# A change to a kernel

A Trainium2 kernel in raw Bass. Each change is traced through the code before it is run; then its result is given, and at the end why.

## The inputs

From the reference program:

~~~python
D_MODEL = 1024
BATCH = 1
SEQ = 2048
DEPTH = 1
HEAD_DIM = 64
ATTN_WIDTH = D_MODEL // 2
N_HEADS = ATTN_WIDTH // HEAD_DIM
N_KV_HEADS = 2
KV_GROUP = N_HEADS // N_KV_HEADS
KV_WIDTH = N_KV_HEADS * HEAD_DIM
WINDOW = 128
ATTN_BLOCK = 128
ROPE_THETA = 10000.0
NEG_INF = -1e30
LRU_WIDTH = D_MODEL - ATTN_WIDTH
LRU_BLOCKS = 8
LRU_BLOCK_DIM = LRU_WIDTH // LRU_BLOCKS
CONV_WIDTH = 4
LRU_C = 8.0
MIX_WIDTH = ATTN_WIDTH + LRU_WIDTH
IN_WIDTH = ATTN_WIDTH + 2 * KV_WIDTH + 2 * LRU_WIDTH
N_EXPERTS = 64
TOP_K = 8
N_GROUPS = 8
TOPK_GROUPS = 4
D_EXPERT = D_MODEL // 4
ROUTED_SCALE = 2.5
MOE_BLOCK = 128
ALPHA = (2.0 * DEPTH) ** 0.25
BETA = (8.0 * DEPTH) ** -0.25
NORM_EPS = 1e-5
kernel_name = "hymba_swa_rglru_moe_deepnorm"
_drawn_inputs = setup_inputs
def setup_inputs(seed: int = 0) -> dict:
    key = jax.random.key(seed)
    ks = jax.random.split(key, 32)
    L = DEPTH
    f32 = jnp.float32
    def nrm(k, shape, scale):
        return jax.random.normal(k, shape, f32) * scale
    u = jax.random.uniform(ks[8], (L, LRU_WIDTH), f32, minval=0.9, maxval=0.999)
    s = u ** (1.0 / LRU_C)
    lam = jnp.log(s) - jnp.log1p(-s)
    return {
        "x": nrm(ks[0], (BATCH, SEQ, D_MODEL), 1.0),
        "w_in": nrm(ks[1], (L, D_MODEL, IN_WIDTH), D_MODEL ** -0.5),
        "conv_w": nrm(ks[2], (L, CONV_WIDTH, LRU_WIDTH), CONV_WIDTH ** -0.5),
        "conv_b": nrm(ks[3], (L, LRU_WIDTH), 0.02),
        "w_rg": nrm(ks[4], (L, LRU_BLOCKS, LRU_BLOCK_DIM, LRU_BLOCK_DIM), LRU_BLOCK_DIM ** -0.5),
        "b_rg": nrm(ks[5], (L, LRU_WIDTH), 0.02),
        "w_ig": nrm(ks[6], (L, LRU_BLOCKS, LRU_BLOCK_DIM, LRU_BLOCK_DIM), LRU_BLOCK_DIM ** -0.5),
        "b_ig": nrm(ks[7], (L, LRU_WIDTH), 0.02),
        "lam": lam,
        "sinks": nrm(ks[9], (L, N_HEADS), 0.5),
        "g_attn": 1.0 + nrm(ks[10], (L, ATTN_WIDTH), 0.02),
        "g_lru": 1.0 + nrm(ks[11], (L, LRU_WIDTH), 0.02),
        "w_out": nrm(ks[12], (L, MIX_WIDTH, D_MODEL), MIX_WIDTH ** -0.5 * BETA),
        "ln1_g": 1.0 + nrm(ks[13], (L, D_MODEL), 0.02),
        "ln1_b": nrm(ks[14], (L, D_MODEL), 0.02),
        "w_router": nrm(ks[15], (L, D_MODEL, N_EXPERTS), D_MODEL ** -0.5),
        "e_bias": nrm(ks[16], (L, N_EXPERTS), 0.01),
        "w_gate": nrm(ks[17], (L, N_EXPERTS, D_MODEL, D_EXPERT), D_MODEL ** -0.5),
        "w_up": nrm(ks[18], (L, N_EXPERTS, D_MODEL, D_EXPERT), D_MODEL ** -0.5),
        "w_down": nrm(ks[19], (L, N_EXPERTS, D_EXPERT, D_MODEL), D_EXPERT ** -0.5 * BETA),
        "ws_gate": nrm(ks[20], (L, D_MODEL, D_EXPERT), D_MODEL ** -0.5),
        "ws_up": nrm(ks[21], (L, D_MODEL, D_EXPERT), D_MODEL ** -0.5),
        "ws_down": nrm(ks[22], (L, D_EXPERT, D_MODEL), D_EXPERT ** -0.5 * BETA),
        "ln2_g": 1.0 + nrm(ks[23], (L, D_MODEL), 0.02),
        "ln2_b": nrm(ks[24], (L, D_MODEL), 0.02),
    }
def setup_inputs(seed=0):
    import zlib
    import numpy as np
    out = dict(_drawn_inputs(seed))
    spreads = {}
    factors = {'b_rg': 4.924, 'b_ig': 4.215, 'sinks': 4.88, 'ln2_g': 2.912, 'ln2_b': 2.849}
    for name, (base, spread) in spreads.items():
        noise = np.random.default_rng([zlib.crc32(name.encode()), seed]).standard_normal(out[name].shape)
        drawn = base * np.exp(spread * noise) if base else spread * noise
        out[name] = __import__('jax').numpy.asarray(drawn.astype(out[name].dtype))
    for name, factor in factors.items():
        out[name] = (out[name] * factor).astype(out[name].dtype)
    return out
~~~

## The kernel

This version passes the check below. Parts that the changes do not touch are left out, as marked.

~~~python
from contextlib import ExitStack
import numpy as np
import concourse.bass as bass
from concourse import mybir
P = 128
D = 1024
SEQ = 2048
TILES = SEQ // P
KC = D // P
HD = 64
HEADS = 8
KVH = 2
# ... lines 13 to 18 left out
GROUP = 4
GT = GROUP * P
GROUPS = TILES // GROUP
EXPERTS = 64
TOP_K = 8
EGROUPS = 8
EG_SIZE = EXPERTS // EGROUPS
TOPK_GROUPS = 4
# ... lines 27 to 33 stand in the diff
NEG = -1e30
LRU_C = 8.0
W_SLOTS = 2
AHEAD = 4
EARLY = 8
HT_AHEAD = 6
TURN = 2
BUNCH = 8
WO_EARLY = 2
WORDS = BLOCKS + AHEAD
NEXT_BIT, RANK_BIT, FIRST_BIT = 6, 12, 19
F = mybir.dt.float32
FR = mybir.dt.float32r
I32 = mybir.dt.int32
# ... lines 48 to 51 left out
def carry_wait(eng, passed):
    eng.sem_inc(passed, 1)
# ... lines 54 to 57 left out
        self.done = sem(name + "_done")
# ... lines 59 to 73 left out
    return bass.AP(tensor=ap.tensor, offset=ap.offset, ap=pairs)
# ... lines 75 to 84 left out
        def sb(name, shape, dt=F):
            return ctx.enter_context(nc.sbuf_tensor(name, shape, dt))
        def sem(name):
            spent.append(nc.alloc_semaphore(name=name))
            return spent[-1]
# ... lines 90 to 101 left out
        rows = sb("rows", [(TAPS + 5) * LC, P])
# ... lines 103 to 106 left out
        sp = sb("sp", [P, 8, LC])
# ... lines 108 to 122 left out
        mx, nm, ds, es, den, dtot, rden = (small[:, i, :] for i in range(7))
# ... lines 124 to 187 left out
        xhi_s = sem("xhi_s")
# ... lines 189 to 192 left out
        x_in = [sem(f"x_in{i}") for i in range(GROUP)]
# ... lines 194 to 379 left out
            def evac_x(t, g):
                u = T["x", t, g]
                u.wait_full(act)
                nc.scalar.activation(xT[0][:, :, t * P:(t + 1) * P], u.tile[:], ACT.Copy).then_inc(xhi_s, 1)
# ... lines 384 to 556 left out
            def low_x(t, g):
                u = T["x", t, g]
                dve.wait_ge(xhi_s, GROUP * g + t + 1)
                at = slice(t * P, (t + 1) * P)
                nc.vector.tensor_tensor(xT[1][:, :, at], u.tile[:], xT[0][:, :, at], ALU.subtract).then_inc(u.bank.done, 1)
# ... lines 562 to 880 left out
            def turn_x(t, g):
                u = T["x", t, g]
                pe.wait_ge(x_in[t], 16 * (g + 1))
                u.wait_free(pe)
                for k in range(KC):
                    m = nc.tensor.transpose(u.tile[:, k, :], x_tile(t, g)[:, k * P:(k + 1) * P], ident[:])
                m.then_inc(u.bank.full, 1)
# ... lines 888 to 966 left out
        self.n, self.turn, self.slot = turn * 2 + k, turn + k // 2, k % 2
    def next(self):
        return Step(self.turn, 1) if self.slot == 0 else Step(self.turn, 2)
    def wait(self, eng, sem, behind=0, per=1, of=None):
# ... lines 971 to 974 left out
    def wait_slot(self, eng, sems, behind=0, per=1):
# ... lines 976 to 992 left out
    last = steps // 2 - 1
# ... lines 994 to 996 left out
def loads_ahead(eng, steps, load, store, last_store=None):
# ... lines 998 to 1002 left out
    turn = steps // 2 - 2
# ... lines 1004 to 1006 left out
def output_and_route(nc, passed, x, w_out, ln1_g, ln1_b, w_router, e_bias, ident, before_h, mixed, ssa, ssl,
# ... lines 1008 to 1010 left out
    HALF = KC // 2
    used_up = []
    routes = [(t, 2) for t in range(0, TILES, 2)]
    with ExitStack() as ctx:
        def sb(name, shape, dt=F):
            return ctx.enter_context(nc.sbuf_tensor(name, shape, dt))
        def ps(name, shape):
            return ctx.enter_context(nc.psum_tensor(name, shape, F))
        def sem(name):
            used_up.append(nc.alloc_semaphore(name=name))
            return used_up[-1]
        wo = wo_view(raw_gu)
        wr = sb("wrouter", [P, KC, EXPERTS])
        before = sb("before", [P, EGROUPS, EGROUPS])
# ... lines 1025 to 1057 left out
        wrow = [sb(f"wrow{i}", [P, 2, EXPERTS]) for i in range(2)]
# ... lines 1059 to 1088 left out
        def _(sp):
# ... lines 1090 to 1093 left out
            def load_x(n):
                if n >= 2:
                    sp.wait_ge(z1_s, n - 1)
# ... lines 1097 to 1103 stand in the diff
            def store_hT(n):
                sp.wait_ge(hT_s, n + 1)
                sp.dma_start(hT_d[n], hT[n % 2][:]).then_inc(hT_out[n % 2], 16)
# ... lines 1107 to 1114 stand in the diff
                sp.dma_start(mT[n][:], hT_d[n]).then_inc(first_in[n], 16)
            load_x(0)
# ... lines 1117 to 1214 left out
        def _(dve):
# ... lines 1216 to 1281 left out
            def allowed(r):
# ... lines 1283 to 1288 left out
                for i in range(w):
                    last = nc.vector.max(top[:, i, :], msel[:, i, :])
                link(last)
                for i in range(w):
                    last = nc.vector.match_replace(out=rep[:, i, :], in_to_replace=top[:, i, :], in_values=msel[:, i, :],
                                                   imm_value=4 * NEG)
                link(last)
            def weights(r):
                t, w = routes[r]
                link(nc.vector.tensor_tensor(mask[:, t:t + w, :], rep[:, 0:w, :], msel[:, 0:w, :], ALU.not_equal))
                for i in range(w):
                    link(nc.vector.tensor_tensor(cum[:, t + i + 1, :], cum[:, t + i, :], mask[:, t + i, :], ALU.add))
                nc.vector.tensor_tensor(wts[:, 0:w, :], sc[r % 2][:, 0:w, :], mask[:, t:t + w, :], ALU.mult).then_inc(used_s, 1)
                dve.wait_ge(used_s, r + 1)
# ... lines 1303 to 1309 stand in the diff
                dve.wait_ge(hi_s, c + 1)
                nc.vector.tensor_tensor(s_lo[:, 2 * c:2 * c + 2, :], raw_gu[:, 1, 2 * c:2 * c + 2, :], s_hi[:, 2 * c:2 * c + 2, :],
                                        ALU.subtract).then_inc(lo_s, 1)
            def feature_low():
                dve.wait_ge(fhi_s, 1)
                nc.vector.tensor_tensor(mT_lo[0][:], mT[0][:], mT_hi[0][:], ALU.subtract).then_inc(flo_s, 1)
            for c in range(WO_EARLY, KC):
                dve.wait_ge(wohi_s, c + 1)
                nc.vector.tensor_tensor(wo_lo[:, c, :], wo[:, c, :], wo_hi[:, c, :], ALU.subtract).then_inc(wolo_s, 1)
# ... lines 1319 to 1352 left out
        def _(pe):
# ... lines 1354 to 1424 left out
            turn(TILES - 1)
            shared_gate_up(0, (2,))
# ... lines 1427 to 1433 stand in the diff
    hT, hT_hi, hT_lo, away, split, guhi_s, gulo_s, loaded = first_weights
    DONE = 2
    DISPATCHED = (0, 2, 3, 3, 3, 3, 2, 0)
    RING = 3
    with ExitStack() as ctx:
        def sb(name, shape, dt=F):
            return ctx.enter_context(nc.sbuf_tensor(name, shape, dt))
        def ps(name, shape):
            return ctx.enter_context(nc.psum_tensor(name, shape, F))
        def sem(name):
            return ctx.enter_context(nc.semaphore(name))
# ... lines 1445 to 1472 left out
        be = sb("be", [P, 4, 2])
# ... lines 1474 to 1482 left out
        zeros = out[0]
# ... lines 1484 to 1499 left out
        pads_out = sem("pads_out")
# ... lines 1501 to 1503 left out
        h_in = [sem(f"h4_in{i}") for i in range(2)]
# ... lines 1505 to 1517 left out
        idx_s = sem("idx_s")
# ... lines 1519 to 1527 left out
        def _(sp):
# ... lines 1529 to 1533 left out
            def load_h(n):
# ... lines 1535 to 1541 stand in the diff
            load_hT(2)
            load_hT(3)
# ... lines 1544 to 1551 stand in the diff
            prefetch_first(sp)
            for n in range(EARLY):
# ... lines 1554 to 1558 left out
                if n == EARLY - 3:
                    sp.wait_ge(gu_s, EARLY)
# ... lines 1561 to 1567 stand in the diff
            for k in range(2):
                pool.wait_ge(row_out[k], 16 * TILES // 2)
                pool.wait_ge(hT_out[k], 16 * TILES // 2)
                pool.wait_ge(kept_out[k], 16 * (TILES - EARLY) // 2)
            nc.gpsimd.memset(zeros[:], 0.0).then_inc(zeroed, 1)
# ... lines 1573 to 1585 stand in the diff
            def high(n):
# ... lines 1587 to 1589 left out
                nc.scalar.activation(hT_hi[n % 2][:], hT[n % 2][:], ACT.Copy).then_inc(hThi_s, 1)
# ... lines 1591 to 1600 left out
            def places(n):
                if compared(n):
                    act.wait_ge(away_s, n // 3 + 1)
                else:
# ... lines 1605 to 1609 left out
                    for k in range(TOP_K):
                        last = nc.scalar.activation(away[n % 2][:, k, :], iota[:, 0:P], ACT.Abs, scale=-1.0, bias=dpf[:, n, k:k + 1])
                    last.then_inc(abs_s, 1)
# ... lines 1613 to 1617 left out
                else:
                    nc.scalar.activation(OP[n % RING][:], away[n % 2][:], ACT.Relu, scale=token[:, TILES + n:TILES + n + 1],
# ... lines 1620 to 1626 stand in the diff
            for n in range(EARLY):
# ... lines 1628 to 1632 left out
                if n == EARLY - 2:
                    act.wait_ge(gu_s, EARLY)
                    act.wait_ge(disp_s, TILES)
                    act.wait_ge(loaded[0], 16)
# ... lines 1637 to 1646 left out
        def _(dve):
# ... lines 1648 to 1706 left out
            def indices():
                dve.wait_ge(disp_s, TILES + 1)
                link(nc.vector.tensor_scalar(none[:], psD[:, 0:BLOCKS], 0.0, blockno[:, 0:1], ALU.is_equal, ALU.mult))
                link(nc.vector.tensor_scalar(some[:], psD[:, 0:BLOCKS], -1.0, float(SEQ), ALU.mult, ALU.add))
# ... lines 1711 to 1716 stand in the diff
                link(nc.vector.tensor_scalar(last_block[:, 0:1], bend[:, EXPERTS - 1:EXPERTS], -1.0, None, ALU.add))
# ... lines 1718 to 1798 left out
        def _(pe):
# ... lines 1800 to 1862 left out
            for n in range(1, EARLY):
# ... lines 1864 to 1870 left out
                if n == EARLY - 2:
                    nc.tensor.matmul(psD[:, 0:BLOCKS], zr[:, 0:P], zr[:], start=False, stop=True, skip_group_check=True).then_inc(disp_s, 1)
# ... lines 1873 to 1882 stand in the diff
            return ctx.enter_context(nc.sbuf_tensor(name, shape, dt))
        def ps(name, shape):
            return ctx.enter_context(nc.psum_tensor(name, shape, F))
        def sem(name):
            return ctx.enter_context(nc.semaphore(name))
        HALF = KC // 2
        gu_hi, gu_lo = gu[:, :, 0], gu[:, :, 1]
        sb("gap5", [P, 112])
        d_hi = sb("d_hi", [P, 2, FE // P, D], FR)
# ... lines 1892 to 1911 stand in the diff
        gu_s = sem("gu5_s")
# ... lines 1913 to 1925 left out
        def within(v, low, high):
            return nc.s_assert_within(v, low, high, skip_runtime_bounds_check_because="the table's fields have these ranges")
# ... lines 1928 to 1935 stand in the diff
                return within((self.word >> RANK_BIT) & (2 * EXPERTS - 1), 1, EXPERTS)
            def slot(self):
                return within((self.word >> RANK_BIT) & 1, 0, 1)
# ... lines 1939 to 1973 left out
        def _(sp):
            with sp.Fori(0, EXPERTS // W_SLOTS - 1) as i:
                for s in range(W_SLOTS):
                    e = i * W_SLOTS + W_SLOTS + s
                    before = sp.value_load(table[0:1, bass.ds(e + WORDS, 1)], min_val=0, max_val=EXPERTS)
                    for w, sm, dst in ((w_gate, gate_in, wgu[:, s, :, 0:FE]), (w_up, up_in, wgu[:, s, :, FE:]),
# ... lines 1980 to 1982 left out
                        else:
                            sp.wait_ge(gulo_s, 2 * before)
# ... lines 1985 to 1991 stand in the diff
                carry_wait(sp, passed)
                sp.wait_ge(gulo_s, 2 * before)
                carry_wait(sp, passed)
                prefetch(sp)
            for sm in (gate_in, up_in, down_in):
# ... lines 1997 to 2021 stand in the diff
                    pool.wait_ge(added[1 - k], (s.turn + k) * 16)
                    carry_wait(pool, passed)
                    nc.gpsimd.indirect_dma_start(out=acc, out_offset=bass.IndirectOffsetOnAxis(ap=si[k][:, 0:1], axis=0),
# ... lines 2025 to 2045 stand in the diff
                act.wait_ge(up_in, e * 16 + 16)
                if before is not None:
# ... lines 2048 to 2050 left out
            def split_down(entry, before):
                e = entry.next()
                act.wait_ge(down_in, e * 16 + 16)
# ... lines 2054 to 2057 left out
            def silu(nth, slot, products):
                act.wait_ge(gu_s, nth)
                if products is not None:
                    act.wait_ge(H_s, products)
                nc.scalar.activation(sg[:], psG[slot][:, 0:FE], ACT.Silu).then_inc(silu_s, 1)
# ... lines 2063 to 2069 stand in the diff
                nexts = entries(act, i * TURN + 1, TURN + 1)
# ... lines 2071 to 2090 stand in the diff
            pieces = list(parts(0, 1))
            def split_first(n):
                dve.wait_ge(*((dhi_s, 1) if n == 2 else (guhi_s, n + 1)))
                carry_wait(dve, passed)
                low(n, *pieces[n])
            def split(entry, n):
                raw = within(entry.next() & 1, 0, 1)
                src, hi, lo = list(parts(raw, 1 - entry.slot()))[n]
                if n == 2:
                    dve.wait_ge(dhi_s, entry.rank() + 1)
                else:
# ... lines 2102 to 2111 stand in the diff
                if not isinstance(nth, int):
# ... lines 2113 to 2128 stand in the diff
            when_first(dve, block1, lambda: split(block1, 1))
            def body(i):
                nexts = entries(dve, i * TURN + 1, TURN + 1)
                for n, s, k in steps(i):
# ... lines 2133 to 2143 stand in the diff
                    nc.vector.tensor_copy(y[k][:, 512:], psY[:, 1, :]).then_inc(y_s[1], 1)
                    when_first(dve, nexts[n + 1], lambda: split(nexts[n + 1], 1))
                    when_first(dve, nexts[n], lambda: split(nexts[n], 2))
# ... lines 2147 to 2159 stand in the diff
                w = entry.slot()
                carry_wait(pe, passed)
                for n, right in enumerate((gu_hi, gu_lo)):
                    for c in range(KC):
                        nc.tensor.matmul(psG[slot][:], xT_hi[slot][:, c, :],
# ... lines 2165 to 2172 stand in the diff
                    m = nc.tensor.matmul(psG[slot][:], xT_lo[slot][:, c, :],
                                         gu_hi[:, bass.ds(w, 1), c, :].rearrange("p a n -> p (a n)"),
                                         start=False, stop=(c == KC - 1))
                m.then_inc(gu_s, 1)
            def turn_H(slot):
                for c in range(2):
# ... lines 2179 to 2199 stand in the diff
                    w, r = words[n].slot(), words[n].rank()
                    gate_up_low(s.n + 2, 1 - k, words[n + 1])
# ... lines 2202 to 2204 left out
                    carry_wait(pe, passed)
                    s.wait(pe, HThi_s)
                    carry_wait(pe, passed)
                    for h in range(2):
                        for part, (left, right) in enumerate(((HT_hi, d_hi), (HT_hi, d_lo), (HT_lo, d_hi))):
                            if h == 0 and part == 2:
                                s.wait(pe, HTlo_s)
                                carry_wait(pe, passed)
# ... lines 2213 to 2217 left out
                    gate_up_high(s.n + 3, k, words[n + 2])
                    pe.wait_ge(H_s, s.n + 2)
# ... lines 2220 to 2230 stand in the diff
    if i < 4:
        return raw_gu[:, 1, 2 * i:2 * i + 2, :].rearrange("p a b -> p (a b)").rearrange("p (k n) -> p k n", k=KC)
    return raw_d[:, 1, i - 4, :].rearrange("p (k n) -> p k n", k=KC)
def share_and_norm(nc, passed, ident, ln2_g, ln2_b, hT_d, acc, out, raw_gu, raw_d, shared_in, hT_in, n_turns, added):
    LATE = TILES - EARLY
    with ExitStack() as ctx:
        def sb(name, shape, dt=F):
            return ctx.enter_context(nc.sbuf_tensor(name, shape, dt))
        def ps(name, shape):
            return ctx.enter_context(nc.psum_tensor(name, shape, F))
        def sem(name):
            return ctx.enter_context(nc.semaphore(name))
# ... lines 2243 to 2588 left out
def decoder_layer(nc, x, w_in, conv_w, conv_b, w_rg, b_rg, w_ig, b_ig, lam, sinks, g_attn, g_lru, w_out,
                  ln1_g, ln1_b, w_router, e_bias, w_gate, w_up, w_down, ws_gate, ws_up, ws_down, ln2_g, ln2_b,
# ... lines 2591 to 2597 stand in the diff
        def sb(name, shape, dt=F):
            return ctx.enter_context(nc.sbuf_tensor(name, shape, dt))
        ident = sb("ident", [P, P])
        ssa = sb("ssa", [P, TILES])
        ssl = sb("ssl", [P, TILES])
        idx = sb("idx", [P, WORDS], I32)
        table = sb("table", [1, WORDS + W_SLOTS + EXPERTS], I32)
        n_turns = sb("n_turns", [1, 1], I32)
        passed = ctx.enter_context(nc.semaphore("passed"))
# ... lines 2607 to 2619 left out
        raw_gu = sb("raw_gu", [P, W_SLOTS, KC, 2 * FE])
        raw_d = sb("raw_d", [P, W_SLOTS, FE // P, D])
# ... lines 2622 to 2626 left out
        wo_hi, wo_lo = (out_weights.enter_context(nc.sbuf_tensor(n, [P, KC, D], FR, side="right")) for n in ("wo_hi", "wo_lo"))
# ... lines 2628 to 2630 left out
        loaded = [ctx.enter_context(nc.semaphore(n)) for n in ("gate_in", "up_in", "down_in")]
# ... lines 2632 to 2634 left out
        added = [ctx.enter_context(nc.semaphore(f"added{i}")) for i in range(2)]
        row_out = [ctx.enter_context(nc.semaphore(f"row_out{i}")) for i in range(2)]
        hT_out = [ctx.enter_context(nc.semaphore(f"hT_out{i}")) for i in range(2)]
        wt_out = [ctx.enter_context(nc.semaphore(f"wt_out{i}")) for i in range(2)]
        shared_hi_s = ctx.enter_context(nc.semaphore("ahead_hi_s"))
        shared_lo_s = ctx.enter_context(nc.semaphore("ahead_lo_s"))
        first_in = [ctx.enter_context(nc.semaphore(f"first_in{i}")) for i in range(2)]
        shared_gu_s = ctx.enter_context(nc.semaphore("shared_gu_s"))
        def prefetch_shared(eng):
            load_expert(eng, *(w.unsqueeze(1) for w in (ws_gate, ws_up, ws_down)), 0, 1, raw_gu, raw_d, [shared_in] * 3)
        def prefetch_shared_again(eng):
            load_expert(eng, *(w.unsqueeze(1) for w in (ws_gate, ws_up, ws_down)), 0, 0, raw_gu, raw_d, [shared_in] * 3)
        def prefetch_hT(eng):
# ... lines 2648 to 2658 stand in the diff
            def sbr(name, shape):
                return routing.enter_context(nc.sbuf_tensor(name, shape, F))
            s_hi = routing.enter_context(nc.sbuf_tensor("s_hi", [P, KC, 2 * FE], FR))
            mask = sbr("mask", [P, TILES, EXPERTS])
            cum = sbr("cum", [P, TILES + 1, EXPERTS])
            dpf = sbr("dpf", [P, TILES, TOP_K])
            dbf = sbr("dbf", [P, TILES, TOP_K])
            consts = (sbr("trif", [P, P]), sbr("iota", [P, BLOCKS]), sbr("token", [P, 2 * TILES]), sbr("blockno", [P, 2]))
            psG0 = routing.enter_context(nc.psum_tensor("psG0", [P, 2 * FE], F))
            psO = routing.enter_context(nc.psum_tensor("psO", [P, 2, 512], F))
            ahead = (s_hi, raw_gu_lo[:, 1], [psG0[:], psO[:, 0, :]], psO, shared_in, shared_hi_s, shared_lo_s, first_in, shared_gu_s)
            def load_consts(eng):
                trif, iota, token, blockno = consts
                eng.dma_start(trif[:], tri_h[:, 0, :]).then_inc(place_in, 16)
                eng.dma_start(iota[:], bcast(iota_h, 0, P)).then_inc(place_in, 16)
                with nc.allow_non_contiguous_dma("small constants"):
                    eng.dma_start(token[:], token_h).then_inc(place_in, 16)
                    eng.dma_start(blockno[:], blockno_h).then_inc(place_in, 16)
            spent = output_and_route(nc, passed, x, w_out, ln1_g, ln1_b, w_router, e_bias, ident, before_h, mixed,
# ... lines 2678 to 2686 stand in the diff
                gu = sbu("gu_split", [P, 2, 2, KC, 2 * FE], FR, "right")
            with ExitStack() as under:
                hT4 = [sbu(f"hT4_{i}", [P, KC, P], F, "right") for i in range(2)]
                hT4_hi = [sbu(f"hT4_hi{i}", [P, KC, P], FR, "right") for i in range(2)]
                hT4_lo = [sbu(f"hT4_lo{i}", [P, KC, P], FR, "right") for i in range(2)]
                away4 = [sbu(f"away4_{i}", [P, TOP_K, P], F, "right") for i in range(2)]
            first_split = ExitStack()
            first_split.enter_context(nc.sbuf_tensor("held_half", [P, 2, KC, 2 * FE], FR, side="right"))
# ... lines 2695 to 2708 stand in the diff
        share_and_norm(nc, passed, ident, ln2_g, ln2_b, hT_d, acc, out, raw_gu, raw_d, shared_in, hT_in, n_turns, added)
# ... lines 2710 to 2740 left out
    consts = shape_constants()
# ... lines 2742 to 2752 left out
~~~

## The check

Each version is built for the chip and then run in the instruction-level simulator with its race detector on. The run must end, and the outputs must be finite and agree with the reference within bounds. A version can fail by a data race, a semaphore race, a deadlock, NaN or inf, wrong values, a read of memory that it has not written, or a refusal by the build. The simulator fills memory that was never written with NaN and refuses most reads of bytes that still belong to an earlier tile.

## Change 1, to the kernel above

~~~diff
--- before.py
+++ after.py
@@ -27,7 +27,10 @@
 FE = 256
 ROUTED_SCALE = 2.5
 BLOCKS = SEQ * TOP_K // P + EXPERTS
-ROW_W = D + EXPERTS
+QUADS = 4
+QP = P // QUADS
+PIECE = (D + EXPERTS) // QUADS
+WIDE = PIECE + EXPERTS // QUADS
 ROWS = SEQ + P
 ALPHA = 2.0 ** 0.25
 EPS = 1e-5
@@ -1097,7 +1100,7 @@
                 sp.dma_start(xt[n % 2][:], x[0, n * P:(n + 1) * P, :]).then_inc(xt_in[n % 2], 16)
             def store_h(n):
                 sp.wait_ge(h_s, n + 1)
-                sp.dma_start(htab[n * P:(n + 1) * P, 0:D], h[n % 2][:]).then_inc(row_out[n % 2], 16)
+                sp.dma_start(htab[n * P:(n + 1) * P, :, 0:D // QUADS], h[n % 2][:].rearrange("p (a w) -> p a w", a=QUADS)).then_inc(row_out[n % 2], 16)
             def store_kept(n):
                 sp.wait_ge(kept_s, n - EARLY + 1)
                 sp.dma_start(acc[n * P:(n + 1) * P, :], kept[:]).then_inc(kept_out[n % 2], 16)
@@ -1107,8 +1110,9 @@
             def store_weights(r):
                 t, w = routes[r]
                 sp.wait_ge(wt_s, r + 1)
-                sp.dma_start(htab[t * P:(t + w) * P, D:ROW_W].rearrange("(t p) e -> p t e", p=P),
-                             wrow[r % 2][:, 0:w, :]).then_inc(wt_out[r % 2], 16)
+                for i in range(w):
+                    sp.dma_start(htab[(t + i) * P:(t + i + 1) * P, :, D // QUADS:PIECE],
+                                 wrow[r % 2][:, i, :].rearrange("p (a e) -> p a e", a=QUADS)).then_inc(wt_out[r % 2], 16)
             def load_feature(n):
                 sp.wait_ge(mlo_s, TILES - 1 + n)
                 sp.wait_ge(hT_out[n], 16)
@@ -1303,7 +1307,7 @@
                 link(nc.vector.tensor_reduce(wsum[:, 0:w], wts[:, 0:w, :], AX.X, ALU.add))
                 link(nc.vector.reciprocal(wrec[:, 0:w], wsum[:, 0:w]))
                 if r >= 2:
-                    dve.wait_ge(wt_out[r % 2], 16 * (r // 2))
+                    dve.wait_ge(wt_out[r % 2], 32 * (r // 2))
                 nc.vector.scalar_tensor_tensor(out=wrow[r % 2][:, 0:w, :], in0=wts[:, 0:w, :], scalar=ROUTED_SCALE,
                                                in1=bcast(wrec[:, 0:w], 2, EXPERTS), op0=ALU.mult, op1=ALU.mult).then_inc(wt_s, 1)
             def split_low(c):
@@ -1427,7 +1431,11 @@
             route(TILES - 1)
             shared_gate_up(1, (0, 2, 1))
     return used_up
-def place_and_share(nc, ident, consts, place_in, mask, cum, dpf, dbf, table, n_turns, idx, xg, gi, gi_s, x_in,
+def gather_pieces(nc, htab, to, at, done):
+    for g in range(QUADS):
+        nc.gpsimd.indirect_dma_start(out=to[:, g, 0:PIECE], out_offset=None, in_=htab.rearrange("r a w -> (r a) w"),
+                                     in_offset=bass.IndirectOffsetOnAxis(ap=at[:, g:g + 1], axis=0)).then_inc(done, 16)
+def place_and_share(nc, ident, consts, place_in, mask, cum, dpf, dbf, table, n_turns, idx, pidx, tails_s, xg, gi, gi_s, x_in,
                     shared_in, raw_gu, raw_d, htab, hT_d, acc, prefetch_first, prefetch_second, row_out, hT_out, wt_out, kept_out, acc_out, spent, ahead, first_weights):
     s_hi, s_lo, psG, psO, _, _, _, _, gu_s = ahead
     trif, iota, token, blockno = consts
@@ -1535,7 +1543,7 @@
                 sp.wait_ge(row_out[n % 2], 16 * (n // 2 + 1))
                 if n >= 2:
                     sp.wait_ge(out_s, n - 1)
-                sp.dma_start(h[n % 2][:], htab[n * P:(n + 1) * P, 0:D]).then_inc(h_in[n % 2], 16)
+                sp.dma_start(h[n % 2][:].rearrange("p (a w) -> p a w", a=QUADS), htab[n * P:(n + 1) * P, :, 0:D // QUADS]).then_inc(h_in[n % 2], 16)
             def store(n):
                 sp.wait_ge(out_s, n + 1)
                 sp.dma_start(acc[n * P:(n + 1) * P, :], out[n % 2][:]).then_inc(acc_out[n % 2], 16)
@@ -1544,8 +1552,9 @@
             load_h(0)
             load_h(1)
             sp.wait_ge(zeroed, 1)
-            sp.dma_start(htab[SEQ:ROWS, 0:D], zeros[:]).then_inc(pads_out, 16)
-            sp.dma_start(htab[SEQ:ROWS, D:ROW_W], zeros[:, 0:EXPERTS]).then_inc(pads_out, 16)
+            pads = htab[SEQ:ROWS].rearrange("r a w -> r (a w)")
+            sp.dma_start(pads[:, 0:D], zeros[:]).then_inc(pads_out, 16)
+            sp.dma_start(pads[:, D:], zeros[:, 0:EXPERTS]).then_inc(pads_out, 16)
             sp.dma_start(acc[SEQ:ROWS, :], zeros[:]).then_inc(pads_out, 16)
             load_hT(4)
             load_hT(5)
@@ -1561,7 +1570,7 @@
                     prefetch_second(sp)
             for k in range(2):
                 sp.wait_ge(kept_out[k], 16 * (TILES - EARLY) // 2)
-                sp.wait_ge(wt_out[k], 16 * TILES // 4)
+                sp.wait_ge(wt_out[k], 16 * TILES // 2)
             sp.wait_ge(pads_out, 48)
         @block.gpsimd
         def _(pool):
@@ -1573,13 +1582,14 @@
             nc.clear_and_free_semaphores(spent)
             pool.wait_ge(pads_out, 48)
             for k in range(2):
-                pool.wait_ge(wt_out[k], 16 * TILES // 4)
-            pool.wait_ge(idx_s, 2)
+                pool.wait_ge(wt_out[k], 16 * TILES // 2)
             for k in range(2):
-                nc.gpsimd.tensor_copy(gi[k][:], idx[:, k:k + 1]).then_inc(gi_s, 1)
+                nc.gpsimd.memset(xg[k][:, :, PIECE:WIDE], 0.0).then_inc(tails_s, 1)
+            pool.wait_ge(idx_s, 3)
+            for k in range(2):
+                nc.gpsimd.tensor_copy(gi[k][:], pidx[:, k, :]).then_inc(gi_s, 1)
                 pool.wait_ge(gi_s, k + 1)
-                nc.gpsimd.indirect_dma_start(out=xg[k][:], out_offset=None, in_=htab,
-                                             in_offset=bass.IndirectOffsetOnAxis(ap=gi[k][:, 0:1], axis=0)).then_inc(x_in[k], 16)
+                gather_pieces(nc, htab, xg[k], gi[k], x_in[k])
         @block.scalar
         def _(act):
             nc.scalar.activation(cumb[:], cum[:], ACT.Copy).then_inc(cast_s, 1)
@@ -1620,7 +1630,7 @@
                                          bias=token[:, n:n + 1]).then_inc(hotp_s, 1)
             high(2)
             for k in range(2):
-                act.wait_ge(wt_out[k], 16 * TILES // 4)
+                act.wait_ge(wt_out[k], 16 * TILES // 2)
             silu(0)
             for raw, hi, lo in d_pieces:
                 nc.scalar.activation(hi, raw, ACT.Copy).then_inc(shared_hi_s, 1)
@@ -1711,6 +1721,12 @@
                 nc.vector.tensor_tensor(idx[:, 0:BLOCKS], none[:], some[:], ALU.add).then_inc(idx_s, 1)
                 nc.vector.tensor_scalar(idx[:, BLOCKS:WORDS], zr[:, 0:AHEAD], blockno[:, 0:1], float(SEQ), ALU.add,
                                         ALU.add).then_inc(idx_s, 1)
+                dve.wait_ge(idx_s, 2)
+                for a in range(QUADS):
+                    for g in range(QUADS):
+                        last = nc.vector.tensor_scalar(pidx[a * QP:(a + 1) * QP, :, g], idx[g * QP:(g + 1) * QP, :], float(QUADS), float(a),
+                                                       ALU.mult, ALU.add)
+                last.then_inc(idx_s, 1)
             def ranks_of_used():
                 link(nc.vector.tensor_scalar(used[:], nb[:], 0.0, None, ALU.is_gt))
                 link(nc.vector.tensor_tensor_scan(out=rank[:], data0=one[:], data1=used[:], initial=0.0, op0=ALU.mult, op1=ALU.add))
@@ -1873,10 +1889,11 @@
                     table_row()
                 if n + 2 >= EARLY:
                     down(n)
-def load_expert(eng, w_gate, w_up, w_down, expert, slot, wgu, wd, loaded):
+def load_expert(eng, w_gate, w_up, w_down, expert, slot, wgu, wd, loaded, by_run=False):
     for w, sm, dst in zip((w_gate, w_up, w_down), loaded, (wgu[:, slot, :, 0:FE], wgu[:, slot, :, FE:], wd[:, slot])):
-        eng.dma_start(dst, w[0, expert].rearrange("(k p) n -> p k n", p=P)).then_inc(sm, 16)
-def experts(nc, passed, w_gate, w_up, w_down, ident, htab, acc, table, n_turns, idx, xg, gi, gi_s, x_in, acc_out, gu, guhi_s, gulo_s, wgu, wd, loaded, y, si, added,
+        rows = "(p k) n -> p k n" if by_run and w is not w_down else "(k p) n -> p k n"
+        eng.dma_start(dst, w[0, expert].rearrange(rows, p=P)).then_inc(sm, 16)
+def experts(nc, passed, w_gate, w_up, w_down, ident, htab, acc, table, n_turns, idx, pidx, tails_s, xg, gi, gi_s, x_in, acc_out, gu, guhi_s, gulo_s, wgu, wd, loaded, y, si, added,
             prefetch_shared, prefetch_hT):
     with ExitStack() as ctx:
         def sb(name, shape, dt=F):
@@ -1892,20 +1909,23 @@
         d_lo = sb("d_lo", [P, 2, FE // P, D], FR)
         xT_hi = [sb(f"xT_hi{i}", [P, KC, P], FR) for i in range(2)]
         xT_lo = [sb(f"xT_lo{i}", [P, KC, P], FR) for i in range(2)]
+        xF = [sb(f"xF{i}", [P, KC + 1, P]) for i in range(2)]
         sg = sb("sg5", [P, FE])
         H = [sb(f"H5_{i}", [P, FE]) for i in range(2)]
         HT_hi = sb("HT_hi", [P, FE // P, P], FR)
         HT_lo = sb("HT_lo", [P, FE // P, P], FR)
         pairw = [sb(f"pairw{i}", [P, 1]) for i in range(2)]
         psG = [ps(f"psG5_{i}", [P, 2 * FE]) for i in range(2)]
-        psX = [ps(f"psX5_{i}", [P, HALF, P]) for i in range(2)]
+        psW = ps("psW5", [P, P])
         psH = ps("psH5", [P, 512])
         psY = ps("psY5", [P, 2, 512])
         gate_in, up_in, down_in = loaded
         si_s = sem("si_s")
-        turned = [sem(f"turned{i}") for i in range(2)]
-        xhi_s = [sem(f"xhi_s{i}") for i in range(2)]
-        xlo_s = [sem(f"xlo_s{i}") for i in range(2)]
+        turned_s = sem("turned_s")
+        wturn_s = sem("wturn_s")
+        next_gi_s = sem("next_gi_s")
+        xhi_s = sem("xhi_s5")
+        xlo_s = sem("xlo_s5")
         pairw_s = sem("pairw_s")
         dhi_s = sem("dhi_s")
         dlo_s = sem("dlo_s")
@@ -1928,8 +1948,9 @@
         class Entry:
             def __init__(self, word):
                 self.word = word
-            def expert(self):
-                return within(self.word & (EXPERTS - 1), 0, EXPERTS - 1)
+            def column(self):
+                share = EXPERTS // QUADS
+                return within((self.word & (EXPERTS - 1)) + (self.word & (EXPERTS - share)), 0, P - 1)
             def next(self):
                 return within((self.word >> NEXT_BIT) & (EXPERTS - 1), 0, EXPERTS - 1)
             def rank(self):
@@ -1985,7 +2006,8 @@
                         carry_wait(sp, passed)
                         sp.wait_ge(sm, e * 16)
                         carry_wait(sp, passed)
-                        sp.dma_start(dst, w[0, bass.ds(e, 1)].rearrange("a (k p) n -> p (a k) n", p=P)).then_inc(sm, 16)
+                        rows = "a (k p) n -> p (a k) n" if sm is down_in else "a (p k) n -> p (a k) n"
+                        sp.dma_start(dst, w[0, bass.ds(e, 1)].rearrange(rows, p=P)).then_inc(sm, 16)
             for s, prefetch in enumerate((prefetch_shared, prefetch_hT)):
                 before = sp.value_load(table[0:1, WORDS + EXPERTS + s:WORDS + EXPERTS + s + 1], min_val=0, max_val=EXPERTS)
                 sp.wait_ge(dlo_s, before)
@@ -1997,25 +2019,18 @@
                 sp.wait_ge(sm, 16 * EXPERTS)
         @block.gpsimd
         def _(pool):
-            def gather(b, slot, nth):
-                nc.gpsimd.tensor_copy(gi[slot][:], idx[:, bass.ds(b, 1)] if not isinstance(b, int) else idx[:, b:b + 1]).then_inc(gi_s, 1)
-                pool.wait_ge(gi_s, nth)
-                carry_wait(pool, passed)
-                nc.gpsimd.indirect_dma_start(out=xg[slot][:], out_offset=None, in_=htab,
-                                             in_offset=bass.IndirectOffsetOnAxis(ap=gi[slot][:, 0:1], axis=0)).then_inc(x_in[slot], 16)
             for b in range(2, AHEAD):
-                pool.wait_ge(turned[1], b - 1)
-                pool.wait_ge(pairw_s, b - 1)
-                gather(b, b % 2, b + 1)
+                pool.wait_ge(turned_s, b - 1)
+                nc.gpsimd.tensor_copy(gi[b % 2][:], pidx[:, b, :]).then_inc(gi_s, 1)
+                pool.wait_ge(gi_s, b + 1)
+                gather_pieces(nc, htab, xg[b % 2], gi[b % 2], x_in[b % 2])
             for k in range(2):
                 pool.wait_ge(acc_out[k], 16 * EARLY // 2)
             def body(i):
                 for n, s, k in steps(i):
-                    pool.wait_ge(turned[1], s.n + 3)
-                    pool.wait_ge(pairw_s, s.n + 3)
+                    pool.wait_ge(next_gi_s, s.n + 1)
                     carry_wait(pool, passed)
-                    gather(s.n + AHEAD, k, s.n + AHEAD + 1)
-                    nc.gpsimd.tensor_copy(si[k][:], idx[:, bass.ds(s.n, 1)]).then_inc(si_s, 1)
+                    gather_pieces(nc, htab, xg[k], gi[k], x_in[k])
                     s.wait(pool, si_s)
                     for h in range(2):
                         s.wait(pool, y_s[h])
@@ -2025,21 +2040,28 @@
                                                  in_=y[k][:], in_offset=None, compute_op=ALU.add).then_inc(added[k], 16)
             nt = turns(pool, body)
             for k in range(2):
-                pool.wait_ge(x_in[k], nt * (16 * TURN // 2) + 16 * AHEAD // 2)
+                pool.wait_ge(x_in[k], nt * (16 * QUADS * TURN // 2) + 16 * QUADS * AHEAD // 2)
             carry_wait(pool, passed)
         @block.scalar
         def _(act):
-            def evac_x(nth, slot):
-                for h in range(2):
-                    act.wait_ge(turned[h], nth)
-                    nc.scalar.activation(xT_hi[slot][:, h * HALF:(h + 1) * HALF, :], psX[h][:], ACT.Copy).then_inc(xhi_s[h], 1)
+            def high_x(nth, slot):
+                act.wait_ge(turned_s, nth)
+                nc.scalar.activation(xT_hi[slot][:], xF[slot][:, 0:KC, :], ACT.Copy).then_inc(xhi_s, 1)
+            def gather_index(b, slot):
+                act.wait_ge(turned_s, b - 1)
+                carry_wait(act, passed)
+                nc.scalar.activation(gi[slot][:], pidx[:, bass.ds(b, 1), :].rearrange("p a g -> p (a g)"), ACT.Copy).then_inc(next_gi_s, 1)
+            def scatter_index(s, k):
+                act.wait_ge(added[k], s.turn * 16)
+                carry_wait(act, passed)
+                nc.scalar.activation(si[k][:], idx[:, bass.ds(s.n, 1)], ACT.Copy).then_inc(si_s, 1)
             def high(src, dst, done):
                 carry_wait(act, passed)
                 nc.scalar.activation(dst, src, ACT.Copy).then_inc(done, 1)
             block0, block1 = entries(act, 0, 2)
             act.wait_ge(down_in, 16)
             pieces = list(parts(0, 1))
-            evac_x(1, 0)
+            high_x(1, 0)
             def split_gate_up(entry, before):
                 e = entry.next()
                 act.wait_ge(gate_in, e * 16 + 16)
@@ -2063,7 +2085,7 @@
             high(*pieces[2][0:2], dhi_s)
             when_first(act, block0, lambda: split_gate_up(block0, None))
             silu(1, 0, None)
-            evac_x(2, 1)
+            high_x(2, 1)
             when_first(act, block0, lambda: split_down(block0, None))
             when_first(act, block1, lambda: split_gate_up(block1, 1))
             def body(i):
@@ -2071,20 +2093,30 @@
                 for n, s, k in steps(i):
                     s.wait(act, HTps_s)
                     nc.scalar.activation(HT_hi[:], psH[:, 0:FE].rearrange("p (a b) -> p a b", a=2), ACT.Copy).then_inc(HThi_s, 1)
-                    evac_x(s.n + 3, k)
+                    high_x(s.n + 3, k)
+                    gather_index(s.n + AHEAD, k)
                     silu(s.n + 2, 1 - k, s.n + 1)
                     when_first(act, nexts[n + 1], lambda: split_gate_up(nexts[n + 1], s.n + 2))
                     s.wait(act, yps_s[0])
-                    act.wait_ge(added[k], s.turn * 16)
+                    scatter_index(s, k)
                     nc.scalar.activation(y[k][:, 0:512], psY[:, 0, :], ACT.Copy).then_inc(y_s[0], 1)
                     when_first(act, nexts[n], lambda: split_down(nexts[n], s.n + 1))
             turns(act, body)
         @block.vector
         def _(dve):
-            def evac_x(h, nth, slot):
-                dve.wait_ge(xhi_s[h], nth)
-                at = slice(h * HALF, (h + 1) * HALF)
-                nc.vector.tensor_tensor(xT_lo[slot][:, at, :], psX[h][:], xT_hi[slot][:, at, :], ALU.subtract).then_inc(xlo_s[h], 1)
+            def turn_x(slot, gathered, ahead):
+                dve.wait_ge(x_in[slot], gathered * 16 * QUADS)
+                if ahead is not None:
+                    dve.wait_ge(wturn_s, ahead)
+                    dve.wait_ge(xhi_s, ahead)
+                carry_wait(dve, passed)
+                nc.vector.transpose(xF[slot][:, 0:KC, :].rearrange("p c (g j) -> p c g j", g=QUADS),
+                                    xg[slot][:, :, 0:D // QUADS].rearrange("p g (i c) -> p c g i", c=KC))
+                nc.vector.transpose(xF[slot][:, KC, :].rearrange("p (g j) -> p g j", g=QUADS),
+                                    xg[slot][:, :, D // QUADS:WIDE]).then_inc(turned_s, 1)
+            def low_x(nth, slot):
+                dve.wait_ge(xhi_s, nth)
+                nc.vector.tensor_tensor(xT_lo[slot][:], xF[slot][:, 0:KC, :], xT_hi[slot][:], ALU.subtract).then_inc(xlo_s, 1)
             def low(n, src, hi, dst):
                 nc.vector.tensor_tensor(dst, src, hi, ALU.subtract).then_inc(dlo_s if n == 2 else gulo_s, 1)
             block0, block1 = entries(dve, 0, 2)
@@ -2102,10 +2134,10 @@
                     dve.wait_ge(guhi_s, entry.rank() * GU_SPLITS + n + 1)
                 carry_wait(dve, passed)
                 low(n, src, hi, lo)
-            def pair_weight(entry, slot, gathered):
-                dve.wait_ge(x_in[slot], gathered * 16)
+            def pair_weight(entry, nth, slot):
+                dve.wait_ge(wturn_s, nth)
                 carry_wait(dve, passed)
-                nc.vector.tensor_copy(pairw[slot][:], xg[slot][:, bass.ds(entry.expert() + D, 1)]).then_inc(pairw_s, 1)
+                nc.vector.tensor_copy(pairw[slot][:], psW[:, bass.ds(entry.column(), 1)]).then_inc(pairw_s, 1)
             def product(nth, slot):
                 dve.wait_ge(silu_s, nth)
                 dve.wait_ge(pairw_s, nth)
@@ -2113,16 +2145,19 @@
                     dve.wait_ge(HTps_s, nth - 2)
                 nc.vector.scalar_tensor_tensor(out=H[slot][:], in0=psG[slot][:, FE:2 * FE], scalar=pairw[slot][:],
                                                in1=sg[:], op0=ALU.mult, op1=ALU.mult).then_inc(H_s, 1)
+            dve.wait_ge(tails_s, 2)
+            for k in range(2):
+                dve.wait_ge(acc_out[k], 16 * EARLY // 2)
+            turn_x(0, 1, None)
             split_first(1)
-            for h in range(2):
-                evac_x(h, 1, 0)
+            turn_x(1, 1, None)
+            low_x(1, 0)
             split_first(2)
-            pair_weight(block0, 0, 1)
-            pair_weight(block1, 1, 1)
+            pair_weight(block0, 1, 0)
             when_first(dve, block0, lambda: split(block0, 0))
             product(1, 0)
-            for h in range(2):
-                evac_x(h, 2, 1)
+            turn_x(0, 2, 1)
+            low_x(2, 1)
             when_first(dve, block0, lambda: split(block0, 1))
             when_first(dve, block0, lambda: split(block0, 2))
             when_first(dve, block1, lambda: split(block1, 0))
@@ -2133,11 +2168,11 @@
                     s.wait(dve, HThi_s)
                     nc.vector.tensor_tensor(HT_lo[:], psH[:, 0:FE].rearrange("p (a b) -> p a b", a=2), HT_hi[:],
                                             ALU.subtract).then_inc(HTlo_s, 1)
-                    for h in range(2):
-                        evac_x(h, s.n + 3, k)
                     s.wait(dve, H_s)
-                    pair_weight(nexts[n + 1], k, s.turn + 2)
+                    pair_weight(nexts[n], s.n + 2, 1 - k)
+                    low_x(s.n + 3, k)
                     product(s.n + 2, 1 - k)
+                    turn_x(1 - k, s.turn + k + 2, s.n + 2)
                     when_first(dve, nexts[n + 1], lambda: split(nexts[n + 1], 0))
                     s.wait(dve, yps_s[1])
                     dve.wait_ge(added[k], s.turn * 16)
@@ -2147,13 +2182,14 @@
             turns(dve, body)
         @block.tensor
         def _(pe):
-            def turn_x(slot, half):
-                for c in range(HALF):
-                    m = nc.tensor.transpose(psX[half][:, c, :], xg[slot][:, (half * HALF + c) * P:(half * HALF + c + 1) * P], ident[:])
-                m.then_inc(turned[half], 1)
+            def turn_weights(nth, slot):
+                pe.wait_ge(turned_s, nth)
+                if not (isinstance(nth, int) and nth == 1):
+                    pe.wait_ge(pairw_s, nth - 1)
+                carry_wait(pe, passed)
+                nc.tensor.transpose(psW[:], xF[slot][:, KC, :], ident[:]).then_inc(wturn_s, 1)
             def gate_up_high(nth, slot, entry):
-                for h in range(2):
-                    pe.wait_ge(xhi_s[h], nth)
+                pe.wait_ge(xhi_s, nth)
                 pe.wait_ge(gulo_s, entry.rank() * 2)
                 if not isinstance(nth, int):
                     pe.wait_ge(H_s, nth - 2)
@@ -2165,8 +2201,7 @@
                                          right[:, bass.ds(w, 1), c, :].rearrange("p a n -> p (a n)"),
                                          start=(n == 0 and c == 0), stop=False)
             def gate_up_low(nth, slot, entry):
-                for h in range(2):
-                    pe.wait_ge(xlo_s[h], nth)
+                pe.wait_ge(xlo_s, nth)
                 w = entry.slot()
                 carry_wait(pe, passed)
                 for c in range(KC):
@@ -2179,21 +2214,13 @@
                     m = nc.tensor.transpose(psH[:, c * P:(c + 1) * P], H[slot][:, c * P:(c + 1) * P], ident[:])
                 m.then_inc(HTps_s, 1)
             block0, block1 = entries(pe, 0, 2)
-            pe.wait_ge(x_in[0], 16)
-            for h in range(2):
-                turn_x(0, h)
+            turn_weights(1, 0)
             gate_up_high(1, 0, block0)
             gate_up_low(1, 0, block0)
-            pe.wait_ge(x_in[1], 16)
-            for h in range(2):
-                turn_x(1, h)
             gate_up_high(2, 1, block1)
             pe.wait_ge(H_s, 1)
             turn_H(0)
-            pe.wait_ge(x_in[0], 32)
-            for h in range(2):
-                pe.wait_ge(xlo_s[h], 2)
-                turn_x(0, h)
+            turn_weights(2, 1)
             def body(i):
                 words = entries(pe, i * TURN, TURN + 2)
                 for n, s, k in steps(i):
@@ -2220,11 +2247,7 @@
                     pe.wait_ge(HTlo_s, s.n + 1)
                     carry_wait(pe, passed)
                     turn_H(1 - k)
-                    pe.wait_ge(x_in[1 - k], (s.turn + k + 2) * 16 )
-                    carry_wait(pe, passed)
-                    for h in range(2):
-                        pe.wait_ge(xlo_s[h], s.n + 3)
-                        turn_x(1 - k, h)
+                    turn_weights(s.n + 3, k)
             turns(pe, body)
             nc.tensor.matmul(psG[1][:], xT_hi[1][:, 0, :], gu_hi[:, 1, 0, :], start=False, stop=True)
 def late_view(raw_gu, raw_d, i):
@@ -2591,7 +2614,7 @@
                   ident_h, cos_h, sin_h, mask_h, maskf_h, before_h, tri_h, token_h, blockno_h, iota_h, out):
     mixed = nc.dram_tensor("mixed", [TILES, P, KC, P], F).ap()
     split_d = nc.dram_tensor("split_d", [2 * LC, P, 2, KC, P], F).ap()
-    htab = nc.dram_tensor("htab", [ROWS, ROW_W], F).ap()
+    htab = nc.dram_tensor("htab", [ROWS, QUADS, PIECE], F).ap()
     hT_d = nc.dram_tensor("hT_d", [TILES, P, KC, P], F).ap()
     acc = nc.dram_tensor("acc", [ROWS, D], F).ap()
     with ExitStack() as ctx:
@@ -2648,11 +2671,11 @@
             for i in range(HT_AHEAD):
                 eng.dma_start(late_view(raw_gu, raw_d, i), hT_d[EARLY + i]).then_inc(hT_in[i], 16)
         def prefetch_first(eng):
-            load_expert(eng, w_gate, w_up, w_down, 0, 0, raw_gu, raw_d, loaded)
+            load_expert(eng, w_gate, w_up, w_down, 0, 0, raw_gu, raw_d, loaded, by_run=True)
         def prefetch_second(eng):
             for sm in loaded:
                 eng.wait_ge(sm, 16)
-            load_expert(eng, w_gate, w_up, w_down, 1, 1, raw_gu, raw_d, loaded)
+            load_expert(eng, w_gate, w_up, w_down, 1, 1, raw_gu, raw_d, loaded, by_run=True)
         place_in = ctx.enter_context(nc.semaphore("place_in"))
         gathered = ExitStack()
         with ExitStack() as routing:
@@ -2678,9 +2701,11 @@
                              ssa[:], ssl[:], htab, hT_d, mask, cum, raw_gu, raw_d, wo_hi, wo_lo, early, prefetch_shared,
                              row_out, hT_out, wt_out, acc, kept_out, spent, ahead, load_consts)
             out_weights.close()
-            xg = [gathered.enter_context(nc.sbuf_tensor(f"xg{i}", [P, ROW_W], F, side="right")) for i in range(2)]
-            gi = [gathered.enter_context(nc.sbuf_tensor(f"gi{i}", [P, 1], I32, side="right")) for i in range(2)]
+            xg = [gathered.enter_context(nc.sbuf_tensor(f"xg{i}", [P, QUADS, WIDE], F, side="right")) for i in range(2)]
+            gi = [gathered.enter_context(nc.sbuf_tensor(f"gi{i}", [P, QUADS], I32, side="right")) for i in range(2)]
+            pidx = gathered.enter_context(nc.sbuf_tensor("pidx", [P, WORDS, QUADS], I32, side="right"))
             gathered.enter_context(nc.sbuf_tensor("gap_gu", [P, 80], F, side="right"))
+            tails_s = gathered.enter_context(nc.semaphore("tails_s"))
             gi_s = gathered.enter_context(nc.semaphore("gi_s"))
             x_in = [gathered.enter_context(nc.semaphore(f"xg_in{i}")) for i in range(2)]
             with ExitStack() as under:
@@ -2695,14 +2720,14 @@
             guhi_s = gathered.enter_context(nc.semaphore("guhi_s"))
             gulo_s = gathered.enter_context(nc.semaphore("gulo_s"))
             acc_out = [gathered.enter_context(nc.semaphore(f"acc_out{i}")) for i in range(2)]
-            place_and_share(nc, ident, consts, place_in, mask, cum, dpf, dbf, table, n_turns, idx, xg, gi, gi_s, x_in,
+            place_and_share(nc, ident, consts, place_in, mask, cum, dpf, dbf, table, n_turns, idx, pidx, tails_s, xg, gi, gi_s, x_in,
                             shared_in, raw_gu, raw_d, htab, hT_d, acc, prefetch_first, prefetch_second, row_out, hT_out, wt_out, kept_out, acc_out, spent, ahead,
                             (hT4, hT4_hi, hT4_lo, away4, gu[:, 1], guhi_s, gulo_s, loaded))
         first_split.close()
         gathered.enter_context(nc.sbuf_tensor("held_whole", [P, 2, 2, KC, 2 * FE], FR, side="right"))
         y = [sb(f"y5_{i}", [P, D]) for i in range(2)]
         si = [sb(f"si{i}", [P, 1], I32) for i in range(2)]
-        experts(nc, passed, w_gate, w_up, w_down, ident, htab, acc, table, n_turns, idx, xg, gi, gi_s, x_in, acc_out, gu, guhi_s, gulo_s, raw_gu, raw_d,
+        experts(nc, passed, w_gate, w_up, w_down, ident, htab, acc, table, n_turns, idx, pidx, tails_s, xg, gi, gi_s, x_in, acc_out, gu, guhi_s, gulo_s, raw_gu, raw_d,
                 loaded, y, si, added,
                 prefetch_shared_again, prefetch_hT)
         gathered.close()
~~~

### Trace

1. Hunks in order.
- Constants: QP = 32, PIECE = 1088/4 = 272, WIDE = 288, WORDS = 196.
- `store_h`, `load_h`, pads: `htab` is [2176, 4, 272]; piece a holds features 256a to 256a+255 and weights 16a to 16a+15.
- `store_weights`: two DMAs per route on `wt_out`; its waits double.
- `gather_pieces`: four indirect DMAs per block on `x_in`.
- Pool of `place_and_share`: memsets of `xg[k][:, :, 272:288]`, `tails_s`, `gi` copied from `pidx`.
- `indices`: 16 writes of `pidx`, a third `idx_s` increment.
- `load_expert`, SP loop: gate and up rows as "(p k)".
- `experts`: `xF`, `psW` replace `psX`; new semaphores; `column()`.
- Pool, ACT, DVE, PE of `experts`: transposes of x move to DVE; the loop's `gi` and `si` copies move to ACT.
- Allocation: larger `xg`, `gi`, new `pidx`.

2. `wt_out`. Eight routes, four per semaphore, 32 each: 128 = 16·16//2. Route r waits for 32·(r//2), every DMA issued so far on that semaphore, since `store_weights(r)` follows `wt_s`. Partial counts cannot meet it.

3. Layout. `pidx[32a+i', b, g]` = 4·idx[32g+i', b] + a, at most 4·2175+3 = 8703 < 8704 rows. So `xg[32a+i', g, :]` is piece a of token 32g+i'. The Trainium skill, "VectorE: DVE Perf Modes", says the DVE transpose works on 32×32 blocks. Block (c, g) gives `xF[32a+i, c, 32g+j]` = feature 256a+8i+c = 8p+c of token 32g+j, matching "(p k)" with k = c. The weight block gives row 32a+i = expert 16a+i for i < 16, zero above. After the PE transpose expert e sits in column e + (e & 48): e = 21 gives 37 = 32+5; e = 63 gives 111. The pads cover 1024+64 = 1088 columns. Values agree. The `pidx` writes have one SBUF input, so the two-quadrant rule does not apply.

4. Space. SBUF grows by about 9.2 KiB (`xF`), 0.5 KiB (`xg`) and 3.1 KiB (`pidx`) per partition; the total cannot be formed, as allocation lines are left out. PSUM in `experts`: 2+1+1+2 = 6 banks.

5. Block numbering: block j is nth j+1, slot j%2; `turned_s` ≥ j+1 means block j is transposed. `x_in[slot]` reaches 64·(j//2+1) with block j. `turn_x(1-k, s.turn+k+2, ...)` is block n+3: n = 0 waits `x_in[1]` ≥ 128, n = 1 waits `x_in[0]` ≥ 192. The gather of block j+2 waits on the transpose of block j, so each wait is a full count.

6. `xg` and `gi` reuse. `gather_index(n+4, k)` waits `turned_s` ≥ n+3, so block n+2, the last user of `xg[k]` and `gi[k]`, is gathered and transposed. Pool waits `next_gi_s` ≥ n+1. The prologue b = 2, 3 waits `turned_s` ≥ 1, 2. `tails_s` ≥ 2 precedes the first read of the tails.

7. `xF` reuse. `turn_x` for block n+3 overwrites block n+1, waiting `wturn_s` and `xhi_s` ≥ n+2 for the PE and ACT readers. The DVE reader `low_x(n+2)`: PE `gate_up_low(n+2)` waited `xlo_s`, then `gu_s`, `silu_s`, and `product(n+2)` waits `silu_s` before `turn_x`. Prologue `turn_x(0, 2, 1)` is covered alike by `product(1, 0)`. `low_x` reads `xF` after `xhi_s`, which follows `turned_s`.

8. `psW` and `pairw`. `turn_weights(nth)` waits `pairw_s` ≥ nth−1; `pair_weight(nth)` waits `wturn_s` ≥ nth. `pair_weight(n+2)` rewrites `pairw[1-k]` after `s.wait(dve, H_s)`; with the body of `wait` left out, its uses read as ≥ n+1, covering `product(n)`. `nexts[n]` is block n+1, nth n+2: correct.

9. `xT_lo[k]`. `low_x(n+3, k)` overwrites what `gate_up_low(n+1)` read; `H_s` ≥ n+1 implies `gu_s` ≥ n+1. Prologue `low_x(2, 1)` is a first write.

10. `xT_hi[k]`. `high_x(n+3, k)` overwrites what `gate_up_high(n+1)` read. ACT earlier ran `silu(n+1)` with `act.wait_ge(gu_s, nth)`, which closes it.

11. Does the loop lock? Step 0: ACT needs `HTps_s` ≥ 1 (PE prologue) and `turned_s` ≥ 3 (DVE prologue). DVE `pair_weight(2)` needs `turn_weights(2, 1)`, which needs `pairw_s` ≥ 1. `low_x(3)` needs `high_x(3)`. `product(2)` needs `silu(2)`, which needs `gate_up_low(2)` and `xlo_s` ≥ 2. `turn_x` of block 3 needs the pool prologue. Step 1: block 4 needs the pool gather of step 0, which follows `gather_index`. Pool step n+1 gathers block n+5 only after the scatter of step n, which needs `y_s` of step n; block n+5 is wanted in DVE step n+2. No cycle appears.

12. `si[k]` now written by ACT. `scatter_index` waits `added[k]` ≥ 16·turn, so the scatter of step n−2 is complete. For the first write, do `si` and `y` alias earlier tensors? They are allocated after `routing` closes. ACT's first write of `si` comes after `yps_s[0]`, and through `turned_s` after DVE's new `acc_out` waits, so it is no earlier than the write of `y[k]` beside it. ACT reads `idx` and `pidx` after `turned_s`, which follows `x_in`, the gather and pool's `idx_s` ≥ 3. ACT computes in fp32; indices below 8704 are exact.

13. `xF` and `psW` alias tensors of `place_and_share`. The first DVE write follows `acc_out[k]` ≥ 64, i.e. all eight stores, each after `out_s`; `psW` is first written after `turned_s` ≥ 1, hence after the same stores. Other last users there are in left-out lines. `xg` moves on the right side and its memsets follow pool's waits on `row_out`, `hT_out`, `kept_out`, `wt_out`, which come after the projections that read `wo_hi`/`wo_lo`. `pidx` is written after `disp_s`.

14. Loop end, N = 2·nt steps. Gathers run to block N+3; pool waits `x_in[k]` ≥ 64·nt+128, the full total. `pidx` index N+3 ≤ 195 holds as for `idx` before. The last `turn_x` (block N+2) increments `turned_s` to N+3, but ACT and PE wait only up to N+2. The last `turn_weights(N+2)` raises `wturn_s` to N+2, while DVE waits to N+1. So a DVE write of `xF` and a PE write of `psW` have no waiter in the printed lines. Later DVE work includes the `y[k]` copy on `y_s[1]`; a trailing PE matmul without increment also closes the old code. Whether the block end orders them before reuse in `share_and_norm` lies in left-out lines; the printed lines show no conflicting access.

15. Same-engine order. Both transposes write disjoint parts of `xF`; `turned_s` rides on the second, and the Trainium skill, "PSUM — Partial Sum Buffer", gives the VectorE queue as strict FIFO. Likewise `last` for `pidx`; the read of `idx` is behind `dve.wait_ge(idx_s, 2)`. The pool copy into `gi` is followed by the `gi_s` wait. `idx_s` increments come from DVE alone.

16. Forecast. Counts, layout and buffer reuse all close. The riskiest new access is the overwrite of `xF[1-k]` in `turn_x`, closed by the `wturn_s` and `xhi_s` waits and by `silu_s` in `product`. Residual risks: a build refusal (SBUF space, the 4-D transpose, the offset slice `at[:, g:g + 1]`), then a race from aliasing at the phase boundaries. The version is expected to pass.

Verdict before the run: it passes the check (chance of passing: 62 in 100).

### Result

The version passed the check.

## Why change 1 passed

A near version failed with a semaphore race:

~~~text
SemaphoreRace: Activation (I-8752) increments semaphore 110:gi_s from 4 to 5 and is not ordered after Pool (I-8412)'s wait for it >= 4, which can be met by Pool (I-8409) (incremented it to 4) and also by this update: on hardware the wait may pass after either.
~~~

From that version to this one:

~~~diff
--- before.py
+++ after.py
@@ -1924,4 +1924,5 @@
         turned_s = sem("turned_s")
         wturn_s = sem("wturn_s")
+        next_gi_s = sem("next_gi_s")
         xhi_s = sem("xhi_s5")
         xlo_s = sem("xlo_s5")
@@ -2028,5 +2029,5 @@
             def body(i):
                 for n, s, k in steps(i):
-                    pool.wait_ge(gi_s, s.n + AHEAD + 1)
+                    pool.wait_ge(next_gi_s, s.n + 1)
                     carry_wait(pool, passed)
                     gather_pieces(nc, htab, xg[k], gi[k], x_in[k])
@@ -2050,5 +2051,5 @@
                 act.wait_ge(turned_s, b - 1)
                 carry_wait(act, passed)
-                nc.scalar.activation(gi[slot][:], pidx[:, bass.ds(b, 1), :].rearrange("p a g -> p (a g)"), ACT.Copy).then_inc(gi_s, 1)
+                nc.scalar.activation(gi[slot][:], pidx[:, bass.ds(b, 1), :].rearrange("p a g -> p (a g)"), ACT.Copy).then_inc(next_gi_s, 1)
             def scatter_index(s, k):
                 act.wait_ge(added[k], s.turn * 16)
~~~

The change gives `gi` two writers: Pool in the prologue, counted on `gi_s`, and ACT in the loop. Pool's copies raise `gi_s` to 2 in `place_and_share` and to 3 and 4 for b = 2, 3, each followed by Pool's wait for that count, `pool.wait_ge(gi_s, k + 1)` in `place_and_share` and `pool.wait_ge(gi_s, b + 1)` in `experts`.

In the near version `gather_index` also incremented `gi_s`. Its first call, b = 4, waits only `act.wait_ge(turned_s, b - 1)`, so `turned_s` ≥ 3: block 2 is transposed. Nothing there depends on block 3, whose copy raises `gi_s` to 4. This matches the message: ACT's I-8752 moves `gi_s` from 4 to 5 and is not ordered after Pool's wait for ≥ 4 (I-8412), which I-8409 should meet. The rule behind the message: an increment that a wait did not count, but that could also meet it in place of one that it counted, must be ordered after that wait or after the increments that it counted. Had ACT's increment landed first, Pool's wait could have passed, and the gather of block 3 been issued, before Pool's copy into `gi[1]` completed (not run).

This version counts ACT's copies on `next_gi_s`, which Pool awaits with `pool.wait_ge(next_gi_s, s.n + 1)`. In the printed lines each of the two semaphores has one incrementing engine. In the original kernel only Pool incremented `gi_s`. The pass is the simulator's; a chip run is not run.

The trace in hindsight. Two details are false, and neither bears on the verdict. Step 4 gives `xF` about 9.2 KiB, but two tensors of 9·128·4 bytes are 9216 bytes, 9.0 KiB, per partition. Step 12 calls the write of `si` no earlier than that of `y[k]`, but `scatter_index(s, k)` is issued just before it, behind the same waits on `yps_s[0]` and `added[k]`. Steps 6 to 11 carried the forecast. Step 6 named "Pool waits `next_gi_s` ≥ n+1" and step 15 the `gi_s` wait, but neither asked why the two counts are separate; step 16 ranked the `xF` overwrite as riskiest instead. Step 8 guessed the body of `wait`. Steps 4, 12, 13 and 14 rested on left-out lines; step 13 assumed that the waits cover the readers of `wo_hi`/`wo_lo`. The result settles, for the build and the simulator, the SBUF space, the 4-D transpose, the slice `at[:, g:g + 1]`, the aliasing at phase boundaries and the unwaited last `turn_x` and `turn_weights`.

To carry over. When a change moves a producer inside a loop to another engine while the prologue keeps the old one, list every engine that increments the semaphore, and check that the new engine's first increment is ordered after the last prologue wait on it, or after the increments that this wait counts, or goes to a semaphore of its own.
